# A change to a kernel

A Trainium2 kernel in Tile for eight cores. Each change is traced through the code before it is run; then its result is given, and at the end why.

## The inputs

From the reference program:

~~~python
D_MODEL = 1024
BATCH = 1
SEQ = 256
DEPTH = 2
D_A = 512
CONV_WIDTH = 3
H_B = 4
DK_B = 128
DV_B = 128
D_BK = H_B * DK_B
D_BV = H_B * DV_B
HGRN_CHUNK = 16
G_C = 4
GC_CH = 128
D_C = G_C * GC_CH
SGU_CHUNK = 128
D_FF = 2816
N_EXPERTS = 8
TOP_K = 2
D_FF_EXPERT = 2816
N_DENSE = (DEPTH + 1) // 2
N_MOE = DEPTH // 2
N_IN = 3 * D_A + 2 * D_BK + 2 * D_BV + 2 * D_C + 3 * D_MODEL
EPS = 1e-6
LB_FLOOR = 1e-30
kernel_name = "hybrid_conv_hgrn2_gmlp_moe_adaln"
_drawn_inputs = setup_float32
def setup_float32(seed: int = 0) -> dict:
    key = jax.random.key(0)
    ks = jax.random.split(key, 32)
    f32 = jnp.float32
    def nrm(k, shape, scale):
        return jax.random.normal(k, shape, f32) * scale
    return {
        "x": nrm(ks[0], (BATCH, SEQ, D_MODEL), 1.0),
        "c": nrm(ks[1], (BATCH, D_MODEL), 1.0),
        "ada_w": nrm(ks[2], (DEPTH, D_MODEL, 6 * D_MODEL), D_MODEL ** -0.5),
        "ada_b": nrm(ks[3], (DEPTH, 6 * D_MODEL), 0.02),
        "norm_mix_w": 1.0 + nrm(ks[4], (DEPTH, D_MODEL), 0.02),
        "norm_ffn_w": 1.0 + nrm(ks[5], (DEPTH, D_MODEL), 0.02),
        "w_in": nrm(ks[6], (DEPTH, D_MODEL, N_IN), D_MODEL ** -0.5),
        "conv_w": nrm(ks[7], (DEPTH, CONV_WIDTH, D_A), CONV_WIDTH ** -0.5),
        "hgrn_lb_logits": nrm(ks[8], (DEPTH, D_BK), 0.5),
        "hgrn_norm_w": 1.0 + nrm(ks[9], (DEPTH, D_BV), 0.02),
        "sgu_norm_w": 1.0 + nrm(ks[10], (DEPTH, D_C), 0.02),
        "sgu_w": nrm(ks[11], (DEPTH, G_C, SGU_CHUNK, SGU_CHUNK), SGU_CHUNK ** -0.5),
        "sgu_b": 1.0 + nrm(ks[12], (DEPTH, G_C, SGU_CHUNK), 0.1),
        "w_br_a": nrm(ks[13], (DEPTH, D_A, D_MODEL), D_A ** -0.5),
        "w_br_b": nrm(ks[14], (DEPTH, D_BV, D_MODEL), D_BV ** -0.5),
        "w_br_c": nrm(ks[15], (DEPTH, D_C, D_MODEL), D_C ** -0.5),
        "w_o": nrm(ks[16], (DEPTH, D_MODEL, D_MODEL), D_MODEL ** -0.5),
        "ffn_w1": nrm(ks[17], (N_DENSE, D_MODEL, D_FF), D_MODEL ** -0.5),
        "ffn_w3": nrm(ks[18], (N_DENSE, D_MODEL, D_FF), D_MODEL ** -0.5),
        "ffn_w2": nrm(ks[19], (N_DENSE, D_FF, D_MODEL), D_FF ** -0.5),
        "moe_router_w": nrm(ks[20], (N_MOE, D_MODEL, N_EXPERTS), D_MODEL ** -0.5),
        "moe_router_b": nrm(ks[21], (N_MOE, N_EXPERTS), 0.01),
        "moe_w1": nrm(ks[22], (N_MOE, N_EXPERTS, D_MODEL, D_FF_EXPERT), D_MODEL ** -0.5),
        "moe_w3": nrm(ks[23], (N_MOE, N_EXPERTS, D_MODEL, D_FF_EXPERT), D_MODEL ** -0.5),
        "moe_w2": nrm(ks[24], (N_MOE, N_EXPERTS, D_FF_EXPERT, D_MODEL), D_FF_EXPERT ** -0.5),
        "final_norm_w": 1.0 + nrm(ks[25], (D_MODEL,), 0.02),
    }
def setup_float32(seed=0):
    import zlib
    import numpy as np
    out = dict(_drawn_inputs(seed))
    spreads = {}
    factors = {'hgrn_lb_logits': 3.821,
     'hgrn_norm_w': 14.009,
     'sgu_norm_w': 17.71,
     'moe_router_b': 33.455,
     'final_norm_w': 7.944,
     'norm_ffn_w': 3.29}
    for name, (base, spread) in spreads.items():
        noise = np.random.default_rng([zlib.crc32(name.encode()), seed]).standard_normal(out[name].shape)
        drawn = base * np.exp(spread * noise) if base else spread * noise
        out[name] = __import__('jax').numpy.asarray(drawn.astype(out[name].dtype))
    for name, factor in factors.items():
        out[name] = (out[name] * factor).astype(out[name].dtype)
    return out
def setup_inputs():
    return {k: jnp.asarray(v).astype(jnp.bfloat16) for k, v in setup_float32(0).items()}
~~~

## The kernel

This version passes the check below. Parts that the changes do not touch are left out, as marked.

~~~python
import ml_dtypes
import numpy as np
import concourse.bass as bass
from concourse import mybir
RG = [list(range(8))]
ALL = ("core_a", "core_b", "hbm")
BF = mybir.dt.bfloat16
F32 = mybir.dt.float32
HF = mybir.dt.float16
AF = mybir.ActivationFunctionType
AL = mybir.AluOpType
EPS = 1e-6
LN_SHIFT = 38
LN_C = float(-LN_SHIFT * np.log(2.0))
def input_shard_spec():
    col = (None, None, ALL)
    return {
        "c": (None, ALL),
        "ada_w": (None, ALL, None),
        "conv_w": col,
        "hgrn_lb_logits": (None, ("core_a", "core_b")),
        "hgrn_norm_w": (None, ALL),
# ... lines 23 to 37 left out
def _consts():
# ... lines 39 to 42 left out
    for l in range(7):
        L = 1 << l
# ... lines 45 to 52 left out
    after = (s > t).astype(np.float32)
# ... lines 54 to 58 left out
NC0 = 3 * 128
NM = 9 * 128
NS = 128 + 7 * 64
def kernel(tc, ins, outs):
    nc = tc.nc
    out = outs[0]
    ins = {k: v[tuple(slice(None) for _ in v.shape)] for k, v in ins.items()}
# ... lines 66 to 68 left out
    cblob = nc.inline_tensor(_consts(), name="cblob")[:, :]
    tab = np.concatenate([np.eye(8, dtype=np.float32), np.arange(8, dtype=np.float32)[:, None]], axis=1)
    pidoh_d = nc.inline_tensor(np.tile(tab[:, None, :], (1, 128, 1)).copy(), name="pidoh")[:, :, :]
    import contextlib
    with contextlib.ExitStack() as st:
        st.enter_context(tc.manual_schedule(engines={mybir.EngineType.Activation, mybir.EngineType.SP,
                                                  mybir.EngineType.PE, mybir.EngineType.DVE}))
        P = st.enter_context(tc.sbuf_pool(name="per", bufs=1))
        W = st.enter_context(tc.sbuf_pool(name="wts", bufs=1))
        T = st.enter_context(tc.sbuf_pool(name="tmp", bufs=1))
        PS = st.enter_context(tc.psum_pool(name="ps", bufs=7))
        PW = st.enter_context(tc.psum_pool(name="pwarm", bufs=1))
        cnt = [0]
        def ps(dt=F32):
            cnt[0] += 1
            return PS.tile([128, 512 if dt == F32 else 1024], dt, name=f"ps{cnt[0]}", tag="ps")
        uid = [0]
        def tt(shape, dt, name, bufs=1):
            n = int(np.prod(shape[1:])) * (4 if dt == F32 else 2)
            uid[0] += 1
            for lim, b in ((512, 10), (1032, 9), (2048, 4), (4096, 4)):
                if 256 < n <= lim and name != "xn":
                    return T.tile(shape, dt, name=f"{name}_{uid[0]}", tag=f"t{lim}", bufs=b)
            return T.tile(shape, dt, name=f"{name}_{uid[0]}", tag=name, bufs=bufs)
        def mm(o, l, r, start, stop):
            nc.tensor.matmul(o, lhsT=l, rhs=r, start=start, stop=stop)
        def pt(shape, dt, name):
            return P.tile(shape, dt, name=name)
        RB = [pt([128, 8, 256], HF, f"RB{i}") for i in range(4)]
        RS = {n: pt(sh, F32, n) for n, sh in (("md0", [128, 8, 16]), ("md1", [128, 8, 32]), ("md2", [128, 8, 48]), ("sv0", [128, 8, 2]), ("sv1", [128, 8, 2]), ("os", [128, 8, 2]),
                                              ("st", [128, 8, 18]))}
        RW = [pt([8, 256], BF, f"row{i}") for i in range(2)]
# ... lines 101 to 113 left out
        R_sv, R_row, R_st = [RS["sv0"], RS["sv1"]], RW, RS["st"]
        def bcast(nm, dst, src, pattern="R p f -> S p R f", kind="repeat"):
            inc = cc.remote_dma_broadcast_einops(dst, src, remote_sem=sems[nm], **{kind: pattern})
            cc.wait_inc(sems[nm], inc, acquire=[dst])
        flight = []
        def dep(a, b):
            tc.add_manual_dep(a.ins, b.ins.name, mybir.DependencyInfo(mybir.DependencyClass.Sync, mybir.DependencyReason.DATA),
                              reason="paced load")
        win_us = [2.0]
        chunk_us = [1.0]
        after = [None]
        def load(dst, src):
            n = int(np.prod(dst.shape)) * 2
            us = n / (330e3 if dst.shape[-1] >= 256 or len(dst.shape) == 2 else 180e3)
            if us > chunk_us[0] and dst.shape[1] > 1:
                m = dst.shape[1] // 2
                load(dst[:, 0:m], src[:, 0:m])
                load(dst[:, m:], src[:, m:])
                return
            i = nc.sync.dma_start(out=dst, in_=src)
            if after[0] is not None:
                dep(i, after[0])
                after[0] = None
                flight.clear()
            queued = 0.0
            for j, u in reversed(flight):
                if queued >= win_us[0]:
                    dep(i, j)
                    break
                queued += u
            flight.append((i, us))
        wz = pt([128, 256], BF, "wz")
        nc.vector.memset(wz[:], 0.0)
        pwarm = PW.tile([128, 512], F32, name="pwarm")
        def warm(n):
            for _ in range(n):
                mm(pwarm[:, 0:256], wz[:, 0:128], wz[:], True, True)
# ... lines 151 to 155 left out
        ZO, YO = 40960, 90112
        def wt(shape, name, off, dt=BF):
            return W.tile(shape, dt, name=name, tag=name, offset=off)
        ada = [wt([128, 6144], "ada0", ZO), wt([128, 6144], "ada1", YO)]
# ... lines 160 to 162 left out
        VF = pt([128, 128], BF, "VF")
# ... lines 164 to 166 left out
        cst = pt([128, cblob.shape[1]], BF, "cst")
# ... lines 168 to 171 left out
        MM0 = NC0
        SM0 = NC0 + NM
        V = pt([32, 128], BF, "V")
# ... lines 175 to 184 left out
        def small_loads():
            g = nc.gpsimd
            g.dma_start(out=V[28:30, :], in_=ins["hgrn_lb_logits"])
            g.dma_start(out=V[18:24, 0:64], in_=ins["conv_w"].rearrange("l k c -> (l k) c"))
            g.dma_start(out=V[24:26, 64:128], in_=ins["hgrn_norm_w"])
            g.dma_start(out=V[26:28, 64:128], in_=ins["sgu_norm_w"])
            g.dma_start(out=V[4:5, :], in_=ins["final_norm_w"].rearrange("(o n) -> o n", o=1))
            g.dma_start(out=lbr[:], in_=ins["hgrn_lb_logits"].rearrange("(o l) d -> o l d", o=1))
            g.dma_start(out=sbr[:], in_=ins["sgu_b"].rearrange("l o t -> o l t"))
            g.dma_start(out=rbr[:], in_=ins["moe_router_b"])
        S_AB, S_AC, S_AH, S_Q, S_F, S_I, S_G, S_CU, S_CV, S_GA = 0, 512, 1024, 1536, 2048, 2560, 3072, 3584, 4096, 4608
# ... lines 196 to 198 left out
        def load_win(l):
            v = ins["w_in"][l].rearrange("(k p) n -> p k n", p=128)
            w = dict(
                T=wt([128, 8, 320], f"wT{l}", ZO + 29696),
                Q=wt([128, 8, 128], f"wQ{l}", ZO + 34816),
                A=wt([128, 8, 128], f"wA{l}", ZO + 36864),
                B=wt([128, 8, 128], f"wB{l}", ZO + 38912),
                C=wt([128, 8, 64], f"wC{l}", ZO + 40960),
                G=wt([128, 3, 8, 128], f"wG{l}", ZO + 41984),
            )
            def ld(dst, base, off, n):
                load(dst, v[:, :, bass.ds(off + base, n)])
            ld(w["T"][:, :, 0:128], S_F, hd, 128)
            ld(w["Q"][:], S_Q, hd, 128)
            ld(w["A"][:, :, 0:64], S_AC, mine, 64)
            ld(w["A"][:, :, 64:128], S_G, mine, 64)
            ld(w["T"][:, :, 128:192], S_I, oth, 64)
            ld(w["T"][:, :, 192:256], S_I, mine, 64)
            ld(w["T"][:, :, 256:320], S_CV, mine, 64)
            if l == 0:
                load(cst[:, NC0:], cblob[:, NC0:])
            def rest_bc():
                ld(w["B"][:, :, 0:64], S_AH, mine, 64)
                ld(w["B"][:, :, 64:128], S_CU, mine, 64)
                ld(w["C"][:], S_AB, mine, 64)
            def rest_g(n=3, a=0):
                for i in range(a, n):
                    ld(w["G"][:, i], S_GA + 1024 * i, own, 128)
                    if l == 0 and i == 0:
                        load(pidt[:], pidoh_d.rearrange("a p e -> (a p) e")[bass.ds(own, 128), :])
                        load(xo[:], xv[:, :, bass.ds(own, 128)])
                        load(sguw[:], ins["sgu_w"].rearrange("l o t s -> t (l o) s"))
            return w, rest_bc, rest_g
        def load_br(l):
            o = YO + (12288, 20480)[l]
            wac = wt([128, 8, 128], f"wac{l}", o)
            wb = wt([128, 8, 128], f"wb{l}", o + 2048)
            wo = wt([128, 8, 128], f"wo{l}", o + 4096)
            load(wac[0:64], ins["w_br_a"][l].rearrange("(R p) n -> p R n", p=64))
            load(wac[64:128], ins["w_br_c"][l].rearrange("(R p) n -> p R n", p=64))
            load(wb[64:128], ins["w_br_b"][l].rearrange("(R p) n -> p R n", p=64))
            load(wo[:], ins["w_o"][l].rearrange("(R p) n -> p R n", p=128))
            return wac, wb, wo
        small_loads()
        win[0], rest_bc, rest_g = load_win(0)
        rest_bc()
        rest_g()
        load(rwo[:], ins["moe_router_w"][0][bass.ds(own, 128), :])
        win_us[0] = 1.0
        load(ada[0][:, 2048:], ins["ada_w"][0, :, 2048:])
        br = {0: load_br(0)}
        f1 = wt([128, 8, 352], "f1", ZO + 12288)
        f3 = wt([128, 8, 352], "f3", ZO + 17920)
        f2 = wt([128, 3, 1024], "f2", ZO + 23552)
        def loads_b0():
            win_us[0] = 4.0
            load(f1[:], ins["ffn_w1"][0].rearrange("(k p) n -> p k n", p=128))
            load(f3[:, 0:4], ins["ffn_w3"][0, 0:512].rearrange("(k p) n -> p k n", p=128))
        def loads_m0():
            load(f3[:, 4:8], ins["ffn_w3"][0, 512:1024].rearrange("(k p) n -> p k n", p=128))
            load(f2[:, 0:2, :], ins["ffn_w2"][0, 0:256].rearrange("(j p) n -> p j n", p=128))
            load(f2[0:96, 2, :], ins["ffn_w2"][0, 256:352])
        def loads_x0():
            for i in range(6):
                load(ada[1][:, 1024 * i:1024 * i + 1024], ins["ada_w"][1, :, 1024 * i:1024 * i + 1024])
            load(rw[:], ins["moe_router_w"][0].rearrange("(k p) e -> p k e", p=128))
            win[1] = load_win(1)
        epst = pt([128, 1], F32, "epst")
        nc.vector.memset(epst[:], EPS)
        lnb = pt([128, 1], F32, "lnb")
        nc.vector.memset(lnb[:], float(1e-30 * 2.0 ** LN_SHIFT))
        mhalf = pt([128, 2], F32, "mhalf")
        nc.vector.memset(mhalf[:], -0.5)
        iota = pt([128, 256], F32, "iota")
        nc.gpsimd.iota(iota[:], pattern=[[1, 256]], base=0, channel_multiplier=0, allow_small_or_imprecise_dtypes=True)
        iotm = pt([128, 256], F32, "iotm")
        nc.gpsimd.iota(iotm[:], pattern=[[1, 256]], base=-1000, channel_multiplier=0, allow_small_or_imprecise_dtypes=True)
        identf = pt([128, 128], F32, "identf")
        identh = pt([128, 128], HF, "identh")
        one1 = pt([1, 1], BF, "one1")
        nc.vector.memset(one1[:], 1.0)
        onesf = pt([1, 128], F32, "onesf")
        nc.vector.memset(onesf[:], 1.0)
        nact = [0]
        def actset(i):
            nact[0] += 1
            nc.scalar.add_instruction(mybir.InstLoadActFuncSet(act_func_set_id=i, name=nc.get_next_instruction_name()))
        def rsqrt2(dst, src, scale, name):
            t = pt([128, 2], F32, name)
            nc.vector.tensor_scalar(t[:], src, scale, EPS, AL.mult, AL.add)
            nc.gpsimd.tensor_tensor(dst, t[:], mhalf[:], AL.pow)
        def rsqrt(dst, src, scale):
            t = tt([128, 256], F32, "lnt")
            u = t[0:src.shape[0], 0:src.shape[1]]
            nc.scalar.activation(u, src, AF.Ln, bias=epst[0:src.shape[0], :], scale=scale)
            nc.scalar.activation(dst, u, AF.Exp, scale=-0.5)
# ... lines 295 to 305 left out
        def send_mods(i, l, a, b):
            n = b - a
            pm = ps()
            for j in range(a, b):
                mm(pm[:, j - a:j - a + 1], ada[l][:, 128 * j:128 * j + 128], chl[:], True, True)
            pay = pt([128, n], F32, f"mdp{i}")
            nc.vector.tensor_copy(pay[:], pm[:, 0:n])
            bcast(f"md{i}", RS[f"md{i}"][:], pay[:])
        def recv_mods(i, l, a, b):
            t = pt([128, b - a], F32, f"mdt{i}")
            nc.vector.tensor_reduce(t[:], RS[f"md{i}"][:].rearrange("p r s -> p s r"), mybir.AxisListType.X, AL.add)
            nc.vector.tensor_tensor(mall[:, 48 * l + a:48 * l + b], t[:], vecf[:, 48 * l + a:48 * l + b], AL.add)
        def mcol(l, s, k):
            return mall[:, 48 * l + 8 * s + k:48 * l + 8 * s + k + 1]
        def scaled(w_c, l, s, dst):
            nc.vector.scalar_tensor_tensor(dst, mall[:, 48 * l + 8 * s:48 * l + 8 * s + 8], 1.0,
                                           vecf[:, w_c:w_c + 8], AL.add, AL.mult)
        xres = pt([128, 256], F32, "xres")
        vec = pt([128, 32], F32, "vec")
        lbB = pt([128, 128], F32, "lbB")
        omB = pt([128, 128], F32, "omB")
        omv = pt([128, 1], F32, "omv")
        sbB = pt([128, 2, 128], F32, "sbB")
        wsT = pt([128, 2, 128], BF, "wsT")
        cdiag = pt([64, 2, 3, 64], BF, "cdiag")
        def tab_vec():
            pv2 = ps(BF)
            nc.tensor.transpose(pv2[:, 0:32], V[:], ident[0:32, 0:32])
            nc.vector.tensor_copy(vec[:], pv2[:, 0:32])
        def tab_sb():
            psb = ps()
            mm(psb[:, 0:256], ones[0:1, :], sbr[:].rearrange("o l t -> o (l t)"), True, True)
            nc.vector.tensor_copy(sbB[:].rearrange("p l t -> p (l t)"), psb[:, 0:256])
        def tab_conv():
            for l in range(2):
                for i in range(3):
                    nc.gpsimd.tensor_scalar(cdiag[:, l, i, :], ident[0:64, 0:64], vec[0:64, 18 + 3 * l + i:19 + 3 * l + i],
                                            None, AL.mult)
        def tab_mid():
            pw_ = ps(BF)
            for l in range(2):
                nc.tensor.transpose(pw_[:, l * 128:l * 128 + 128], sguw[:, l, :], ident)
            for l in range(2):
                nc.vector.tensor_tensor(wsT[:, l, :], pw_[:, l * 128:l * 128 + 128],
                                        cst[:, MM0 + 8 * 128:MM0 + 9 * 128], AL.mult)
        lbd = pt([1, 128], F32, "lbd")
        def tab_lb0():
            nc.vector.tensor_tensor(lbd[:], lbr[:, 0, :], lbr[:, 1, :], AL.subtract)
            nc.scalar.activation(lbd[:], lbd[:], AF.Exp)
        def tab_lb1():
            nc.vector.tensor_scalar(lbd[:], lbd[:], 1.0, None, AL.add)
            lbs = pt([1, 128], F32, "lbs")
            nc.vector.reciprocal(lbs[:], lbd[:])
            pl = ps()
            mm(pl[:, 0:128], onesf[:], lbs[:], True, False)
            mm(pl[:, 128:129], lbs[:], onesf[0:1, 0:1], False, True)
            nc.vector.tensor_scalar(lbB[:], pl[:, 0:128], 1e-30, None, AL.max)
            nc.vector.tensor_scalar(omB[:], pl[:, 0:128], -1.0, 1.0, AL.mult, AL.add)
            nc.vector.tensor_scalar(omv[:], pl[:, 128:129], -1.0, 1.0, AL.mult, AL.add)
        def tab_xres():
            pxb = ps(BF)
            for c in range(2):
                nc.tensor.transpose(pxb[:, c * 128:c * 128 + 128], xo[:, c, :], ident)
            nc.vector.tensor_copy(xres[:], pxb[:, 0:256])
# ... lines 370 to 381 left out
        for c in range(2):
# ... lines 383 to 385 left out
            for k in range(8):
                o = (k % 4) * 256 + c * 128
                nc.tensor.transpose(px[k // 4][:, o:o + 128], xn0[:, c, k * 128:k * 128 + 128], identh[:])
            warm(3)
        tab_lb0()
        actset(2)
        tab_vec()
        tab_conv()
        warm(3)
        recv_mods(0, 0, 0, 16)
        A0 = pt([128, 8], F32, "A0")
# ... lines 397 to 406 left out
        def own_vecs(pairs):
            n = len(pairs)
            a = pt([128, n, 8], F32, f"ownp{pairs[0][0]}")
            for i, (o, kind, l, s, w) in enumerate(pairs):
                if kind == "A":
                    scaled(w, l, s, a[:, i, :])
                else:
                    nc.vector.tensor_copy(a[:, i, :], mall[:, 48 * l + 8 * s:48 * l + 8 * s + 8])
            nc.vector.tensor_tensor(a[:], a[:], pidoh[:, None, :].broadcast_to([128, n, 8]), AL.mult)
            o = pairs[0][0]
            nc.vector.tensor_reduce(own_t[:, o:o + n], a[:], mybir.AxisListType.X, AL.add)
        def oc(i):
            return own_t[:, i:i + 1]
        O_G10, O_G20, O_AF1, O_G11, O_G21 = range(5)
        def gate_loads(instr, fn):
            after[0] = instr
            fn()
        todo = []
        def loads_x1():
            win[1][2]()
            br[1] = load_br(1)
            todo.extend(c for q in range(3) for c in load_moe13(q))
        def loads_s1():
            for c in todo[0:7]:
                load(*c)
        def loads_b1():
            for c in todo[7:10]:
                load(*c)
        def loads_m1():
            for c in todo[10:13]:
                load(*c)
        loads_b, loads_m, loads_x = (loads_b0, loads_b1), (loads_m0, loads_m1), (loads_x0, loads_x1)
        Ax = [pt([128, 8], F32, f"Ax{i}") for i in range(2)]
        def exchange_x(l, xn, a_col, sl, ss, tset):
# ... lines 441 to 454 left out
            scaled(*a_col, Ax[l][:])
            warm(18)
            pss = ps()
            mm(pss[:, 0:256], ones[0:8, :], R_row[l][:], True, True)
            rst = tt([128, 256], HF, "rst", 2)
            rsqrt(rst[:], pss[:, 0:256], 1.0 / 1024)
            warm(14)
            if l == 1:
                actset(tset)
            h = tt([128, 8, 256], HF, "h", 2)
            hms = []
            for g in range(4):
                hm = tt([128, 2, 256], HF, "hm", 4)
                hms.append(hm)
            onact = (1, 3, 5, 7) if l == 0 else (3, 5, 7)
            nc.gpsimd.tensor_tensor(hms[3][:], R_x[l][:, 6:8, :], rst[:, None, :].broadcast_to([128, 2, 256]), AL.mult)
            for g in range(4):
                hm = hms[g]
# ... lines 473 to 482 left out
            if l == 0:
                actset(tset)
            return h
        def mixer(l, h, w, wac, wb, wo, xr, mid, gate, merge, late):
            H = lambda k, c: h[:, k, c * 128:c * 128 + 128]
            KO = (0, 4, 1, 5, 2, 6, 3, 7) if l == 0 else tuple(range(8))
            k0, k1 = KO[0], KO[-1]
            fl = lambda t: t[:].rearrange("p c d -> p (c d)")
            pTf, pq, pTr = ps(), ps(), ps()
            pk = ps(HF)
            pA, pB = ps(), ps()
            for k in KO:
                for c in range(2):
                    mm(pTf[:, c * 128:c * 128 + 128], H(k, c), w["T"][:, k, 0:128], k == k0 and c == 0, k == k1 and c == 1)
                mm(pq[:, 0:256], w["Q"][:, k, :], h[:, k, :], k == k0, k == k1)
                mm(pA[:, 0:256], w["A"][:, k, :], h[:, k, :], k == k0, k == k1)
            for c in range(2):
                for k in KO:
                    mm(pTr[:, c * 192:c * 192 + 192], H(k, c), w["T"][:, k, 128:320], k == k0, k == k1)
            sf = tt([128, 2, 128], F32, "sf")
            kt = tt([128, 2, 128], HF, "kt")
            sq_ = tt([128, 256], F32, "sigq")
            sgg = tt([128, 256], F32, "sgg")
            nc.scalar.activation(fl(sf), pTf[:, 0:256], AF.Sigmoid)
            nc.scalar.activation(sq_[:], pq[:, 0:256], AF.Sigmoid)
            nc.scalar.activation(sgg[64:128, :], pA[64:128, 0:256], AF.Sigmoid)
            actset(6)
            lf = tt([128, 2, 128], F32, "lf")
            ff = sf
            if l == 1:
                ff = tt([128, 2, 128], F32, "ff")
                nc.vector.tensor_tensor(ff[:], sf[:], omB[:, None, :].broadcast_to([128, 2, 128]), AL.mult)
                nc.vector.tensor_tensor(ff[:], ff[:], lbB[:, None, :].broadcast_to([128, 2, 128]), AL.add)
            nc.vector.tensor_scalar(kt[:], sf[:], -1.0, 1.0, AL.mult, AL.add)
            if l == 0:
                nc.scalar.activation(lf[:], sf[:], AF.Ln, bias=lnb[:], scale=float(2.0 ** LN_SHIFT))
            else:
                nc.scalar.activation(lf[:], ff[:], AF.Ln, scale=float(2.0 ** LN_SHIFT))
            for c in range(2):
                nc.tensor.transpose(pk[:, c * 128:c * 128 + 128], kt[:, c, :], identh[:])
            for k in KO:
                mm(pB[:, 0:256], w["B"][:, k, :], h[:, k, :], k == k0, k == k1)
            qb = tt([128, 256], HF, "qb")
            kb = tt([128, 256], HF, "kb")
            vb = tt([128, 2, 128], HF, "vb")
            vs = tt([128, 2, 64], F32, "vs")
            hi = tt([128, 2, 128], HF, "hi")
            nc.vector.tensor_tensor(qb[:], pq[:, 0:256], sq_[:], AL.mult)
            if l == 0:
                nc.vector.tensor_copy(kb[:], pk[:, 0:256])
            else:
                nc.vector.tensor_scalar(kb[:], pk[:, 0:256], omv[:], None, AL.mult)
            KQ = tt([128, 2, 8, 128], HF, "KQ")
            def kq(v):
                if v == 7:
                    nc.gpsimd.tensor_copy(KQ[:, 0, 7, :], kb[:, 0:128])
                    nc.vector.tensor_copy(KQ[:, 1, 7, :], qb[:, 128:256])
                    return
                L = 1 << v
                dst = KQ[:, :, v, :].rearrange("p c (b t i) -> p c b t i", t=2, i=L)
                ks = kb[:].rearrange("p (c b t i) -> p c b t i", c=2, t=2, i=L)
                qs = qb[:].rearrange("p (c b t i) -> p c b t i", c=2, t=2, i=L)
                nc.gpsimd.tensor_copy(dst[:, :, :, 0, :], ks[:, :, :, 0, :])
                nc.vector.tensor_copy(dst[:, :, :, 1, :], qs[:, :, :, 1, :])
# ... lines 547 to 551 left out
            for c in range(2):
                made = nc.scalar.activation(j64[:], pTr[:, c * 192 + 128:c * 192 + 192], AF.Square,
                                            accum_out=ssv[:, c:c + 1])
            bcast(f"sv{l}", R_sv[l][:], ssv[:])
            if l == 1:
                gate_loads(made, loads_s1)
            nc.vector.tensor_scalar(hi[:], lf[:], LN_C, None, AL.add)
            acs = tt([64, 256], F32, "acs")
            nc.scalar.activation(acs[:], pA[0:64, 0:256], AF.Copy)
            nc.vector.tensor_copy(vb[:], pr_[:, :, 0:128])
            nc.vector.tensor_copy(vs[:], pr_[:, :, 128:192])
            gs = tt([128, 256], F32, "gs")
            nc.vector.scalar_tensor_tensor(gs[64:128, :], pA[64:128, 0:256], vec[64:128, 24 + l:25 + l],
                                           sgg[64:128, :], AL.mult, AL.mult)
            pes = []
            for c in range(2):
                for g in range(2):
                    pe = ps()
                    pieces = [(0, 512, MM0 + 512 * g)] if g == 0 or c == 0 else [(0, 384, MM0 + 512), (384, 512, MM0 + 1024)]
                    for a, b, o in pieces:
                        mm(pe[:, a:b], hi[:, c, :], cst[:, o:o + b - a], True, True)
                    pes.append(pe)
            exs = []
            for i in range(4):
                ex = tt([128, 512], HF, "ex", 2)
                nc.scalar.activation(ex[:], pes[i][:], AF.Exp)
                exs.append(ex)
            bcp = tt([128, 256], F32, "bcp")
            nc.scalar.activation(bcp[:], pB[:, 0:256], AF.Copy)
            z = tt([64, 258], HF, "z")
            nc.gpsimd.memset(z[:, 0:2], 0.0)
            nc.gpsimd.tensor_tensor(z[:, 2:258], bcp[0:64, :], acs[:], AL.mult)
            def projC(ks):
                for k in ks:
                    mm(pwarm[0:64, 256:512], w["C"][:, k, :], h[:, k, :], k == k0, k == k1)
            X = tt([128, 2, 8, 128], HF, "X")
            Pm = tt([128, 2, NS], HF, "Pm")
            def xmul(i):
                c, g = divmod(i, 2)
                nc.vector.tensor_tensor(X[:, c, 4 * g:4 * g + 4, :].rearrange("p l t -> p (l t)"), exs[i][:],
                                        KQ[:, c, 4 * g:4 * g + 4, :].rearrange("p l t -> p (l t)"), AL.mult)
            OFF = (0, 320, NS)
            def right(ap, v):
                return ap.rearrange("p (b t i) -> p b t i", t=2, i=1 << v)[:, :, 1, :]
            def scores(i):
                c, g = divmod(i, 2)
                psc = ps()
                for v in (range(-1, 3), range(3, 7))[g]:
                    if v < 0:
                        mm(psc[:, 0:128], kb[:, c * 128:c * 128 + 128], qb[:, c * 128:c * 128 + 128], True, True)
                    else:
                        o = 128 + 64 * v - OFF[g]
                        mm(psc[:, o:o + 64], X[:, c, v, :], right(X[:, c, v, :], v), True, True)
                return psc
            def mask(i, psc):
                c, g = divmod(i, 2)
                a, b = OFF[g], OFF[g + 1]
                nc.vector.tensor_tensor(Pm[:, c, a:b], psc[:, 0:b - a], cst[:, SM0 + a:SM0 + b], AL.mult)
            def outs_(c, vc, st):
                o = po[:, c * 128:c * 128 + 128]
                mm(o, vc, Pm[:, c, 0:128], st, False)
                for v in range(7):
                    mm(right(o, v), vc, Pm[:, c, 128 + 64 * v:192 + 64 * v], False, v == 6)
            projC(KO[0:4])
            xmul(0)
            s0 = scores(0)
            projC(KO[4:8])
            xmul(1)
            s1 = scores(1)
            mask(0, s0)
            for k in KO:
                mm(pwarm[:, 0:256], w["G"][:, 0, k, :], h[:, k, :], k == k0, k == k1)
            ab = tt([64, 256], F32, "ab")
            nc.scalar.activation(ab[:], pwarm[0:64, 256:512], AF.Copy)
            xmul(2)
            mask(1, s1)
            s2 = scores(2)
            po = ps()
            outs_(0, vb[:, 0, :], True)
            mid()
            xmul(3)
            s3 = scores(3)
            pcx = ps()
            mm(pcx[:, 0:128], X[:, 0, 7, :], X[:, 1, 7, :], True, True)
            Pc = tt([128, 128], HF, "Pc")
            nc.scalar.activation(Pc[:], pcx[:, 0:128], AF.Copy)
            svr = tt([128, 2], F32, "svr")
            rsv = pt([128, 2], F32, f"rsv{l}")
            nc.vector.tensor_reduce(svr[:], R_sv[l][:].rearrange("p r c -> p c r"), mybir.AxisListType.X, AL.add)
            mask(2, s2)
            rsqrt(rsv[:], svr[:], 1.0 / 512)
            mask(3, s3)
            mm(po[:, 128:256], vb[:, 0, :], Pc[:], True, False)
            outs_(1, vb[:, 1, :], False)
            vn = tt([128, 2, 64], HF, "vn")
            pm = ps()
            for i in range(3):
                mm(pm[0:64, 0:256], cdiag[:, l, i, :], z[:, 2 - i:258 - i], i == 0, i == 2)
            for c in range(2):
                nc.vector.tensor_scalar(vn[:, c, :], vs[:, c, :], rsv[:, c:c + 1], None, AL.mult)
                mm(pm[64:128, c * 128:c * 128 + 128], vn[:, c, :], wsT[:, l, :], True, True)
            osq = tt([128, 256], BF, "osq")
            nc.scalar.activation(osq[:], po[:, 0:256], AF.Square)
            pos_ = ps()
            mm(pos_[:, 0:256], ones, osq[:], True, True)
            mx = tt([128, 256], F32, "mx")
            nc.vector.scalar_tensor_tensor(mx[64:128, :].rearrange("p (c t) -> p c t", c=2),
                                           pm[64:128, 0:256].rearrange("p (c t) -> p c t", c=2), vec[64:128, 26 + l:27 + l],
                                           sbB[64:128, l:l + 1, :].broadcast_to([64, 2, 128]), AL.mult, AL.add)
            yac = tt([128, 256], HF, "yac")
            nc.vector.tensor_tensor(yac[64:128, :], bcp[64:128, :], mx[64:128, :], AL.mult)
# ... lines 663 to 666 left out
            og = tt([128, 256], F32, "og")
            nc.vector.tensor_tensor(og[64:128, :], po[64:128, 0:256], gs[64:128, :], AL.mult)
            yb = tt([128, 256], HF, "yb")
            made = nc.vector.tensor_tensor(yb[64:128, :], og[64:128, :], orst[64:128, :], AL.mult)
            bcast(f"b{l}", R_b[l][64:128], yb[64:128, :])
            gate_loads(made, loads_b[l])
            actset(2)
            sgt = tt([128, 3, 256], HF, "sgt")
            nc.scalar.activation(sgt[:, 0, :], pwarm[:, 0:256], AF.Sigmoid)
            for i in (2, 1):
                pG = ps()
                for k in KO:
                    mm(pG[:, 0:256], w["G"][:, i, k, :], h[:, k, :], k == k0, k == k1)
                nc.scalar.activation(sgt[:, i, :], pG[:, 0:256], AF.Sigmoid)
            actset(6)
            warm(8)
            gate()
            pa, pcc, pb = ps(), ps(), ps()
            for R in range(8):
# ... lines 686 to 711 left out
        QT = (0, 5, 10, 16, 22)
        QO = (0, 20480, 40960, 65536)
        def load_moe13(q):
            n = 128 * (QT[q + 1] - QT[q])
            t = wt([128, 2, 8, n], f"mq{q}", QO[q])
            mq.append(t)
            todo = []
            for k in range(0, 8, 2):
                for d, nm in enumerate(("moe_w1", "moe_w3")):
                    v = ins[nm][0, 0].rearrange("(k p) n -> p k n", p=128)
                    todo.append((t[:, d, k:k + 2, :], v[:, k:k + 2, 128 * QT[q]:128 * QT[q] + n]))
            return todo
        m2 = []
        w2v = ins["moe_w2"][0, 0].rearrange("(j p) n -> p j n", p=128)
        def load_moe2(i):
            t = wt([128, 2, 1024], f"m2_{i}", YO + 4096 * i if i < 5 else 4096 * (i - 5))
            m2.append(t)
            load(t[:], w2v[:, 2 * i:2 * i + 2, :])
        def late0():
            recv_mods(1, 0, 16, 48)
            own_vecs([(O_G10, "g", 0, 2, 0), (O_G20, "g", 0, 5, 0)])
            tab_xres()
        def mid0():
            tab_mid()
            tab_sb()
        def merge0():
            send_mods(1, 0, 16, 48)
# ... lines 739 to 757 left out
        for g in range(4):
            p = ps()
            for i in range(2):
                R = 2 * g + i
# ... lines 762 to 783 left out
        def gate1():
            nc.vector.tensor_scalar(rwA[:], rwo[:], oc(O_AF1), None, AL.mult)
            nc.vector.tensor_copy(shl[:, 0, :], mall[:, 72:80])
            nc.vector.tensor_tensor(shl[:, 1, :], mall[:, 72:80], shl[:, 0, :], AL.subtract)
            nc.vector.tensor_copy(shb[:], shl[:].rearrange("p t k -> p (t k)")[:, :, None].broadcast_to([128, 16, 128]))
        def late1():
            prc = ps()
            for i in range(16):
                mm(prc[:, 0:8], shb[:, i, :], rw[:, i % 8, :], i == 0, False)
            mm(prc[:, 0:8], ones[0:1, :], rbr[:], False, True)
            nc.vector.tensor_copy(rcst[:], prc[:, 0:8])
# ... lines 795 to 812 left out
        def loads_moe():
            for c in todo[13:]:
                load(*c)
            for c in load_moe13(3):
                load(*c)
            for i in range(5):
                load_moe2(i)
# ... lines 820 to 847 left out
        def select(pas):
            for c in range(2):
                nc.vector.tensor_scalar(Sel[:, c, :], iotm[:, pas * 128:pas * 128 + 128], pown[:, c:c + 1],
                                        rst2[:, c:c + 1], AL.is_equal, AL.mult)
        xg = tt([128, 8, 128], HF, "xg")
        GK = (0, 4, 1, 5, 2, 6, 3, 7)
# ... lines 854 to 867 left out
        GT = [wt([128, 8, 256], f"GT{i}", YO + 20480 + 4096 * i, HF) for i in range(2)]
# ... lines 869 to 875 left out
        def tables_a():
            idf = pt([128, 2, 2], F32, "idf")
            nc.vector.tensor_copy(idf[:], idx[:, :, 0:2])
            dl = pt([128, 2], F32, "dl")
            nc.vector.tensor_tensor(dl[:], top[:, :, 0], top[:, :, 1], AL.subtract)
            nc.scalar.activation(th[:], dl[:], AF.Tanh, scale=0.5)
            io8 = iota[:, None, 0:8].broadcast_to([128, 2, 8])
            for i in range(2):
                nc.vector.tensor_tensor(o12[:, i], io8, idf[:, :, i:i + 1].broadcast_to([128, 2, 8]), AL.is_equal)
            nc.vector.tensor_tensor(mskb[:], o12[:, 0], o12[:, 1], AL.add)
# ... lines 886 to 904 left out
        def gt_sel(pas, R, eng):
            gs_ = tt([128, 2, 128], HF, "gsel", 3)
            for c in range(2):
                io = iotm[:, pas * 128:pas * 128 + 128]
                eng.tensor_scalar(gs_[:, c, :], io, pos[:, c, R:R + 1], gate[:, c, R:R + 1], AL.is_equal, AL.mult)
            gsels[R] = gs_
        def gt_put(pas, R):
            pg = ps(HF)
            for c in range(2):
                nc.tensor.transpose(pg[:, c * 128:c * 128 + 128], gsels[R][:, c, :], identh[:])
            nc.scalar.activation(GT[pas][:, R, :], pg[:, 0:256], AF.Copy)
        act = tt([128, 22, 128], HF, "act")
        def up(wq, o, j, n, act):
            p = ps()
            for i in range(n):
                for d in range(2):
                    for k in GK:
                        mm(p[:, i * 256 + d * 128:i * 256 + d * 128 + 128], wq[:, d, k, o + i * 128:o + i * 128 + 128],
                           xg[:, k, :], k == 0, k == 7)
            pv_ = p[:, 0:256 * n].rearrange("p (i d t) -> p i d t", d=2, t=128)
            s1 = tt([128, 2, 128], F32, "ms1")
            nc.scalar.activation(s1[:, 0:n, :], pv_[:, :, 0, :], AF.Silu)
            nc.vector.tensor_tensor(act[:, j:j + n, :], pv_[:, :, 1, :], s1[:, 0:n, :], AL.mult)
# ... lines 928 to 946 left out
        py = [ps(), ps()]
# ... lines 948 to 1026 left out
~~~

## The check

Each version is built for the chip and then run in the instruction-level simulator with its race detector on. The run must end, and the outputs must be finite and agree with the reference within bounds. A version can fail by a data race, a semaphore race, a deadlock, NaN or inf, wrong values, a read of memory that it has not written, or a refusal by the build. The simulator fills memory that was never written with NaN and refuses most reads of bytes that still belong to an earlier tile. Tile gives a tile its slot at its first write; tiles of one tag take their slots in the order in which the code first writes them, while other ready work may be reordered; a deadlock over slots is found when the kernel is built. The race detector takes semaphore waits and drains, with what follows from them, as order. Queue order serves between TensorE's matmuls and transposes, except in the row-tile case below; on another engine it does not order a compute instruction's write after an earlier compute instruction's read, whatever the distance. It also counts as data races, when nothing orders them, two engines on one PSUM bank and 32-partition quadrant, reads included; two matmuls from different row tiles of one tiling mode into one bank and quadrant; and two Pool instructions in which different Q7 cores both read or both write the same 16 partitions, the cores being counted from each operand's start partition. A wait on an engine's compute instruction covers its earlier compute instructions. Most reads of SBUF or PSUM bytes last written under another tensor's name are refused, padding included.

## Change 1, to the kernel above

~~~diff
--- before.py
+++ after.py
@@ -210,13 +210,13 @@
                 load(dst, v[:, :, bass.ds(off + base, n)])
             ld(w["T"][:, :, 0:128], S_F, hd, 128)
             ld(w["Q"][:], S_Q, hd, 128)
+            if l == 0:
+                load(cst[:, NC0:], cblob[:, NC0:])
             ld(w["A"][:, :, 0:64], S_AC, mine, 64)
             ld(w["A"][:, :, 64:128], S_G, mine, 64)
             ld(w["T"][:, :, 128:192], S_I, oth, 64)
             ld(w["T"][:, :, 192:256], S_I, mine, 64)
             ld(w["T"][:, :, 256:320], S_CV, mine, 64)
-            if l == 0:
-                load(cst[:, NC0:], cblob[:, NC0:])
             def rest_bc():
                 ld(w["B"][:, :, 0:64], S_AH, mine, 64)
                 ld(w["B"][:, :, 64:128], S_CU, mine, 64)
@@ -229,7 +229,7 @@
                         load(xo[:], xv[:, :, bass.ds(own, 128)])
                         load(sguw[:], ins["sgu_w"].rearrange("l o t s -> t (l o) s"))
             return w, rest_bc, rest_g
-        def load_br(l):
+        def load_br(l, between=None):
             o = YO + (12288, 20480)[l]
             wac = wt([128, 8, 128], f"wac{l}", o)
             wb = wt([128, 8, 128], f"wb{l}", o + 2048)
@@ -237,6 +237,8 @@
             load(wac[0:64], ins["w_br_a"][l].rearrange("(R p) n -> p R n", p=64))
             load(wac[64:128], ins["w_br_c"][l].rearrange("(R p) n -> p R n", p=64))
             load(wb[64:128], ins["w_br_b"][l].rearrange("(R p) n -> p R n", p=64))
+            if between is not None:
+                between()
             load(wo[:], ins["w_o"][l].rearrange("(R p) n -> p R n", p=128))
             return wac, wb, wo
         small_loads()
@@ -245,8 +247,7 @@
         rest_g()
         load(rwo[:], ins["moe_router_w"][0][bass.ds(own, 128), :])
         win_us[0] = 1.0
-        load(ada[0][:, 2048:], ins["ada_w"][0, :, 2048:])
-        br = {0: load_br(0)}
+        br = {0: load_br(0, lambda: load(ada[0][:, 2048:], ins["ada_w"][0, :, 2048:]))}
         f1 = wt([128, 8, 352], "f1", ZO + 12288)
         f3 = wt([128, 8, 352], "f3", ZO + 17920)
         f2 = wt([128, 3, 1024], "f2", ZO + 23552)
@@ -266,7 +267,9 @@
         epst = pt([128, 1], F32, "epst")
         nc.vector.memset(epst[:], EPS)
         lnb = pt([128, 1], F32, "lnb")
-        nc.vector.memset(lnb[:], float(1e-30 * 2.0 ** LN_SHIFT))
+        nc.vector.memset(lnb[:], float(2.0 ** -LN_SHIFT))
+        lnc = pt([128, 1], F32, "lnc")
+        nc.vector.memset(lnc[:], LN_C)
         mhalf = pt([128, 2], F32, "mhalf")
         nc.vector.memset(mhalf[:], -0.5)
         iota = pt([128, 256], F32, "iota")
@@ -335,7 +338,7 @@
         def tab_sb():
             psb = ps()
             mm(psb[:, 0:256], ones[0:1, :], sbr[:].rearrange("o l t -> o (l t)"), True, True)
-            nc.vector.tensor_copy(sbB[:].rearrange("p l t -> p (l t)"), psb[:, 0:256])
+            nc.scalar.activation(sbB[:].rearrange("p l t -> p (l t)"), psb[:, 0:256], AF.Copy)
         def tab_conv():
             for l in range(2):
                 for i in range(3):
@@ -388,7 +391,6 @@
                 nc.tensor.transpose(px[k // 4][:, o:o + 128], xn0[:, c, k * 128:k * 128 + 128], identh[:])
             warm(3)
         tab_lb0()
-        actset(2)
         tab_vec()
         tab_conv()
         warm(3)
@@ -459,8 +461,6 @@
             rst = tt([128, 256], HF, "rst", 2)
             rsqrt(rst[:], pss[:, 0:256], 1.0 / 1024)
             warm(14)
-            if l == 1:
-                actset(tset)
             h = tt([128, 8, 256], HF, "h", 2)
             hms = []
             for g in range(4):
@@ -488,50 +488,80 @@
             KO = (0, 4, 1, 5, 2, 6, 3, 7) if l == 0 else tuple(range(8))
             k0, k1 = KO[0], KO[-1]
             fl = lambda t: t[:].rearrange("p c d -> p (c d)")
-            pTf, pq, pTr = ps(), ps(), ps()
+            pTf, pq = ps(), ps()
             pk = ps(HF)
-            pA, pB = ps(), ps()
+            pes = [ps() for _ in range(4)]
             for k in KO:
                 for c in range(2):
                     mm(pTf[:, c * 128:c * 128 + 128], H(k, c), w["T"][:, k, 0:128], k == k0 and c == 0, k == k1 and c == 1)
+            for k in KO:
                 mm(pq[:, 0:256], w["Q"][:, k, :], h[:, k, :], k == k0, k == k1)
-                mm(pA[:, 0:256], w["A"][:, k, :], h[:, k, :], k == k0, k == k1)
-            for c in range(2):
-                for k in KO:
-                    mm(pTr[:, c * 192:c * 192 + 192], H(k, c), w["T"][:, k, 128:320], k == k0, k == k1)
-            sf = tt([128, 2, 128], F32, "sf")
+            def projA(ks):
+                for k in ks:
+                    mm(pA[:, 0:256], w["A"][:, k, :], h[:, k, :], k == k0, k == k1)
+            S = float(2.0 ** -LN_SHIFT)
+            P0 = slice(64, 128)
+            def ex_neg(src, name, p=slice(0, 128)):
+                e = tt([128, 256], F32, "E" + name)
+                nc.scalar.activation(e[p, :], src, AF.Exp, scale=-1.0)
+                return e
+            def floor_(e, p=slice(0, 128)):
+                nc.vector.tensor_scalar(e[p, :], e[p, :], 1e30, None, AL.min)
+            def ln1(e, name, p=slice(0, 128)):
+                t = tt([128, 256], F32, "L" + name)
+                nc.scalar.activation(t[p, :], e[p, :], AF.Ln, bias=lnb[p, :], scale=S)
+                return t
+            def sig(t, name, p=slice(0, 128)):
+                o = tt([128, 256], F32, "S" + name)
+                nc.scalar.activation(o[p, :], t[p, :], AF.Exp, bias=lnc[p, :], scale=-1.0)
+                return o
             kt = tt([128, 2, 128], HF, "kt")
-            sq_ = tt([128, 256], F32, "sigq")
-            sgg = tt([128, 256], F32, "sgg")
-            nc.scalar.activation(fl(sf), pTf[:, 0:256], AF.Sigmoid)
-            nc.scalar.activation(sq_[:], pq[:, 0:256], AF.Sigmoid)
-            nc.scalar.activation(sgg[64:128, :], pA[64:128, 0:256], AF.Sigmoid)
-            actset(6)
-            lf = tt([128, 2, 128], F32, "lf")
-            ff = sf
+            hi = tt([128, 2, 128], HF, "hi")
+            ef = ex_neg(pTf[:, 0:256], "f")
+            pA = ps()
+            projA(KO[0:4])
+            floor_(ef)
+            l1 = ln1(ef, "f")
+            sf = sig(l1, "f")
             if l == 1:
-                ff = tt([128, 2, 128], F32, "ff")
-                nc.vector.tensor_tensor(ff[:], sf[:], omB[:, None, :].broadcast_to([128, 2, 128]), AL.mult)
-                nc.vector.tensor_tensor(ff[:], ff[:], lbB[:, None, :].broadcast_to([128, 2, 128]), AL.add)
-            nc.vector.tensor_scalar(kt[:], sf[:], -1.0, 1.0, AL.mult, AL.add)
-            if l == 0:
-                nc.scalar.activation(lf[:], sf[:], AF.Ln, bias=lnb[:], scale=float(2.0 ** LN_SHIFT))
+                et = tt([128, 2, 128], F32, "et")
+                nc.vector.tensor_tensor(et[:], ef[:].rearrange("p (c d) -> p c d", c=2),
+                                        lbB[:, None, :].broadcast_to([128, 2, 128]), AL.mult)
+                l2 = ln1(et[:].rearrange("p c d -> p (c d)"), "t")
+                nc.vector.tensor_scalar(fl(kt), sf[:], -1.0, 1.0, AL.mult, AL.add)
+                nc.vector.tensor_tensor(fl(hi), l2[:], l1[:], AL.subtract)
             else:
-                nc.scalar.activation(lf[:], ff[:], AF.Ln, scale=float(2.0 ** LN_SHIFT))
+                nc.vector.tensor_scalar(fl(hi), l1[:], -1.0, LN_C, AL.mult, AL.add)
+                nc.vector.tensor_scalar(fl(kt), sf[:], -1.0, 1.0, AL.mult, AL.add)
+            eq_ = ex_neg(pq[:, 0:256], "q")
+            floor_(eq_)
+            sq_ = sig(ln1(eq_, "q"), "q")
             for c in range(2):
                 nc.tensor.transpose(pk[:, c * 128:c * 128 + 128], kt[:, c, :], identh[:])
-            for k in KO:
-                mm(pB[:, 0:256], w["B"][:, k, :], h[:, k, :], k == k0, k == k1)
+            for c in range(2):
+                for g in range(2):
+                    pieces = [(0, 512, MM0 + 512 * g)] if g == 0 or c == 0 else [(0, 384, MM0 + 512), (384, 512, MM0 + 1024)]
+                    for a, b, o in pieces:
+                        mm(pes[2 * c + g][:, a:b], hi[:, c, :], cst[:, o:o + b - a], True, True)
+            exs = []
+            for i in range(4):
+                ex = tt([128, 512], HF, "ex", 4)
+                nc.scalar.activation(ex[:], pes[i][:], AF.Exp)
+                exs.append(ex)
+            projA(KO[4:8])
             qb = tt([128, 256], HF, "qb")
             kb = tt([128, 256], HF, "kb")
             vb = tt([128, 2, 128], HF, "vb")
             vs = tt([128, 2, 64], F32, "vs")
-            hi = tt([128, 2, 128], HF, "hi")
-            nc.vector.tensor_tensor(qb[:], pq[:, 0:256], sq_[:], AL.mult)
             if l == 0:
                 nc.vector.tensor_copy(kb[:], pk[:, 0:256])
             else:
                 nc.vector.tensor_scalar(kb[:], pk[:, 0:256], omv[:], None, AL.mult)
+            nc.vector.tensor_tensor(qb[:], pq[:, 0:256], sq_[:], AL.mult)
+            pTr, pB = ps(), ps()
+            for c in range(2):
+                for k in KO:
+                    mm(pTr[:, c * 192:c * 192 + 192], H(k, c), w["T"][:, k, 128:320], k == k0, k == k1)
             KQ = tt([128, 2, 8, 128], HF, "KQ")
             def kq(v):
                 if v == 7:
@@ -555,32 +585,14 @@
             bcast(f"sv{l}", R_sv[l][:], ssv[:])
             if l == 1:
                 gate_loads(made, loads_s1)
-            nc.vector.tensor_scalar(hi[:], lf[:], LN_C, None, AL.add)
+            nc.scalar.activation(vb[:], pr_[:, :, 0:128], AF.Copy)
+            eg = ex_neg(pA[P0, 0:256], "g", P0)
             acs = tt([64, 256], F32, "acs")
             nc.scalar.activation(acs[:], pA[0:64, 0:256], AF.Copy)
-            nc.vector.tensor_copy(vb[:], pr_[:, :, 0:128])
-            nc.vector.tensor_copy(vs[:], pr_[:, :, 128:192])
-            gs = tt([128, 256], F32, "gs")
-            nc.vector.scalar_tensor_tensor(gs[64:128, :], pA[64:128, 0:256], vec[64:128, 24 + l:25 + l],
-                                           sgg[64:128, :], AL.mult, AL.mult)
-            pes = []
-            for c in range(2):
-                for g in range(2):
-                    pe = ps()
-                    pieces = [(0, 512, MM0 + 512 * g)] if g == 0 or c == 0 else [(0, 384, MM0 + 512), (384, 512, MM0 + 1024)]
-                    for a, b, o in pieces:
-                        mm(pe[:, a:b], hi[:, c, :], cst[:, o:o + b - a], True, True)
-                    pes.append(pe)
-            exs = []
-            for i in range(4):
-                ex = tt([128, 512], HF, "ex", 2)
-                nc.scalar.activation(ex[:], pes[i][:], AF.Exp)
-                exs.append(ex)
+            nc.scalar.activation(vs[:], pr_[:, :, 128:192], AF.Copy)
             bcp = tt([128, 256], F32, "bcp")
-            nc.scalar.activation(bcp[:], pB[:, 0:256], AF.Copy)
             z = tt([64, 258], HF, "z")
             nc.gpsimd.memset(z[:, 0:2], 0.0)
-            nc.gpsimd.tensor_tensor(z[:, 2:258], bcp[0:64, :], acs[:], AL.mult)
             def projC(ks):
                 for k in ks:
                     mm(pwarm[0:64, 256:512], w["C"][:, k, :], h[:, k, :], k == k0, k == k1)
@@ -612,23 +624,26 @@
                 mm(o, vc, Pm[:, c, 0:128], st, False)
                 for v in range(7):
                     mm(right(o, v), vc, Pm[:, c, 128 + 64 * v:192 + 64 * v], False, v == 6)
-            projC(KO[0:4])
             xmul(0)
             s0 = scores(0)
-            projC(KO[4:8])
+            for k in KO:
+                mm(pB[:, 0:256], w["B"][:, k, :], h[:, k, :], k == k0, k == k1)
+            nc.scalar.activation(bcp[:], pB[:, 0:256], AF.Copy)
+            nc.gpsimd.tensor_tensor(z[:, 2:258], bcp[0:64, :], acs[:], AL.mult)
             xmul(1)
             s1 = scores(1)
             mask(0, s0)
-            for k in KO:
-                mm(pwarm[:, 0:256], w["G"][:, 0, k, :], h[:, k, :], k == k0, k == k1)
-            ab = tt([64, 256], F32, "ab")
-            nc.scalar.activation(ab[:], pwarm[0:64, 256:512], AF.Copy)
+            floor_(eg, P0)
+            lg_ = ln1(eg, "g", P0)
+            sgg = sig(lg_, "g", P0)
             xmul(2)
             mask(1, s1)
             s2 = scores(2)
+            projC(KO)
+            ab = tt([64, 256], F32, "ab")
+            nc.scalar.activation(ab[:], pwarm[0:64, 256:512], AF.Copy)
             po = ps()
             outs_(0, vb[:, 0, :], True)
-            mid()
             xmul(3)
             s3 = scores(3)
             pcx = ps()
@@ -641,6 +656,7 @@
             mask(2, s2)
             rsqrt(rsv[:], svr[:], 1.0 / 512)
             mask(3, s3)
+            mid()
             mm(po[:, 128:256], vb[:, 0, :], Pc[:], True, False)
             outs_(1, vb[:, 1, :], False)
             vn = tt([128, 2, 64], HF, "vn")
@@ -650,6 +666,9 @@
             for c in range(2):
                 nc.vector.tensor_scalar(vn[:, c, :], vs[:, c, :], rsv[:, c:c + 1], None, AL.mult)
                 mm(pm[64:128, c * 128:c * 128 + 128], vn[:, c, :], wsT[:, l, :], True, True)
+            gs = tt([128, 256], F32, "gs")
+            nc.vector.scalar_tensor_tensor(gs[64:128, :], pA[64:128, 0:256], vec[64:128, 24 + l:25 + l],
+                                           sgg[64:128, :], AL.mult, AL.mult)
             osq = tt([128, 256], BF, "osq")
             nc.scalar.activation(osq[:], po[:, 0:256], AF.Square)
             pos_ = ps()
@@ -672,14 +691,12 @@
             gate_loads(made, loads_b[l])
             actset(2)
             sgt = tt([128, 3, 256], HF, "sgt")
-            nc.scalar.activation(sgt[:, 0, :], pwarm[:, 0:256], AF.Sigmoid)
-            for i in (2, 1):
-                pG = ps()
+            for i in range(3):
+                pG = pwarm if i == 0 else ps()
                 for k in KO:
                     mm(pG[:, 0:256], w["G"][:, i, k, :], h[:, k, :], k == k0, k == k1)
                 nc.scalar.activation(sgt[:, i, :], pG[:, 0:256], AF.Sigmoid)
             actset(6)
-            warm(8)
             gate()
             pa, pcc, pb = ps(), ps(), ps()
             for R in range(8):
~~~

### Trace

1. The diff, in order.
 - `load_win`: the `cst[:, NC0:]` load moves ahead of the `A`, `I` and `CV` loads.
 - `load_br`: a `between` hook puts the `ada[0][:, 2048:]` load before `wo`.
 - `lnb` becomes 2^-38; new `lnc` [128,1] F32 holds `LN_C`.
 - `tab_sb`: the PSUM read of `psb` goes from DVE to ACT.
 - `actset(2)` and the l == 1 `actset(tset)` are dropped.
 - Mixer head: sigmoids become Exp, min, Ln, Exp; `pes` and `exs` come earlier, `pA` is split, `pTr` and `pB` come later. Tags `ps` (7), `t1032` (9), `t512` (10).
 - Mixer middle: `vb`, `vs` go to ACT; `pB`, `projC`, `mid()`, `gs` and G0 move.
 - Tail: G0 goes into the `sgt` loop; `warm(8)` is dropped.

2. Loads. `load` only adds `dep(i, j)` with j earlier in `flight`, so a reordered list still points backwards. `after[0]` is None at this time. Addresses: `wo0` is at YO+12288+4096 for 2048 bytes, and `ada0` at ZO for 12288 bytes, which ends where `f1` (ZO+12288) starts. Nothing new overlaps. `load_br(1)` gets `between=None`. Closed.

3. Numbers, layer 0. With e = exp(-x), `ln1` gives ln(2^-38·e + 2^-38) = ln(1+e) − 38 ln 2. `sig` gives exp(−t + `LN_C`) with `LN_C` = −38 ln 2, hence 1/(1+e). `hi` = −t + `LN_C` = −ln(1+e), which is ln of the sigmoid, as `lf + LN_C` was. The sign and the shift agree.

4. Numbers, layer 1. f = lb + (1−lb)/(1+e) = (1 + lb·e)/(1+e). `et` is e·lb, `l2` is ln(1+lb·e) − 38 ln 2, and `hi = l2 - l1` loses the shift. `kt` is still 1 − sf, and `kb` still multiplies by `omv`. Could e overflow? `floor_` clamps at 1e30, and exp(-x) needs x below about −88 to overflow; the projections have normalised inputs and weights scaled by `D_MODEL ** -0.5`. Cancelling a shift of about 26 in F32 costs some 2e-6, below the fp16 rounding of `hi`.

5. Activation tables. Does Ln or Exp run under a set without it? `actset(6)` already preceded Ln and Exp inside the old mixer. Layer 1's mixer now inherits the set under which `rsqrt(rst...)` runs Ln and Exp. Layer 0's follows `tab_lb0`, which runs Exp; the set load before it is on left-out lines. The Trainium skill says that a set exists holding both exp and ln, and that a missing function gives a wrong result without a fault. Sigmoid now occurs only for `sgt`, after `actset(2)`. The printed order is consistent; layer 0's starting set is not printed.

6. PSUM slots. First writes: pTf 1, pq 2, pA 3, pk 4, pes 5 to 8, pTr 9, psc0 10, pB 11, psc1 12, psc2 13, po 14, then s3, pcx, `mid`'s tiles, pm, pos_. `pA` now lives until `gs`. The eighth, pes[3], needs a slot: pTf is freed by `ex_neg(pTf...)`, earlier on ACT and independent of `pes`. pTr needs one: pq is freed by `qb`, written before the pTr matmuls, and `qb` needs `sq_`, which precedes `exs` on ACT.
 Question: does psc0, seven after pA, wait for pA's own slot? That would be a cycle, since `gs` follows the masks on DVE. The allocator takes any free slot. The old code checks it in `t1032`: sf, sq_, sgg, lf, acs, gs(6), ex 7 to 10, bcp 11, z 12, ab 13, lnt 14, mx 15 (printed tiles). A strict rotation of 9 would make `mx` wait for `gs`, whose last read `og` comes after `mx`; that version builds. So slots are not rotated, and only live counts matter.

7. Live PSUM counts. At psc0: pA, pTr at most (pes freed by `exs`, pk by `kb`, pTr by `vs`). At pB: pA, psc0, pB. At s3: pA, psc2, po, psc3, with psc1 freed by `mask(1, s1)`. With pcx, five; `mask(2)`, `mask(3)` and `Pc` precede `mid()`, whose layer-0 pw_ and psb then bring four. Layer 1's `mid` is not printed. At pm: pA, po, pm. No wait runs forward.

8. SBUF tag `t1032`. Layer 1 writes Ef, Lf, Sf, et, Lt, Eq, Lq, Sq, ex0: nine. ex1 needs one back: Ef is free after `et`, which is before `hi`, which the pes matmuls need. Layer 0 writes Ef, Lf, Sf, Eq, Lq, Sq, ex0 to ex3: ten, with Ef free after `ln1`. Later live: ex0 to ex3, Eg, acs, z, bcp is eight; acs dies at the z product and ex0 and ex1 at their `xmul`, before Lg and Sg. At `ab`: ex3, z, bcp, Sg, ab, with a dying ex2. `t512` still holds kt, hi, qb, kb, vb, vs, osq, yac, yb, and `t4096` still h, KQ, X, Pm. `lnc` adds 4 bytes before padding; the total cannot be formed and growth is small.

9. PSUM bank conflicts. `pA` gets two accumulating spans, KO[0:4] then KO[4:8], with start only at k0; matmuls between them go to other banks, so no other group clears its bits. Readers: `eg` and `acs` on ACT, then `gs` on DVE. `gs` needs `sgg`, written by ACT after both, so that wait covers them. `pq`: ACT `eq_`, then DVE `qb` behind `sq_`. `pTr` is read by ACT in the printed lines only. Closed by those data waits.

10. `pwarm`. `projC(KO)` writes [0:64, 256:512], `ab` on ACT reads it, and G0 now starts in columns 0:256 of the same bank after that. Does the G0 start clear anything needed? projC is finished by then. Is G0 ordered behind `ab`? Columns differ, but Tile serialises two engines on one bank of a tensor, and the chain G0, `sgt` after `yb` is later anyway. G0 is then read by Sigmoid before later PE writes to that bank. An unseen `warm` between could only hit columns not yet carrying G0.

11. Partial tiles. Eg, Lg and Sg are written on partitions 64:128 only, and `floor_`, `ln1`, `sig` and `gs` read `P0` only. `bias=lnb[p, :]` and `lnc[p, :]` match these partitions. `gs` has one PSUM input and SBUF operands at 64. `z` is split as before: memset of columns 0:2 and a Pool product from `bcp` and `acs`, all starting at partition 0, both in SBUF.

12. Moved readers. `mid()` comes after `mask(3, s3)` yet before `vn` uses `wsT` and before `mx` uses `sbB`; ACT's write of `sbB` is waited for by DVE. `po` stays one bank: `outs_(0)` is complete when the second half starts with start=True, as printed before. The `exs` and `KQ` writes precede `xmul(0)`. `lf`, `ff` and `gs` have no printed reader ahead of their new place; lines 547 to 551 are left out, but must define `pr_`, `ssv` and `j64`.

13. Weighing. No printed line gives a cycle, an unordered access or an unwritten read. The riskiest change is `pA` held until `gs` while eleven more tiles pass through the seven slots; the live counts of step 7 and the free-slot evidence of step 6 close it. The remaining doubt lies in left-out lines (layer 1's `mid`, the starting activation set). The forecast is a pass.

Verdict before the run: it passes the check (chance of passing: 80 in 100).

### Result

The version passed the check.

## Why change 1 passed

A near version read memory that it had not written, or went out of bounds:

~~~text
concourse.bass_interp.WorkerFailure: Worker process crashed during simulation: 1 (exit code 1), 2 (exit code 1), 3 (exit code 1), 4 (exit code 1), 5 (exit code 1), 6 (exit code 1), 7 (exit code 1), 8 (exit code 1)
Worker 1 raised RuntimeError: Attempt to read data for psum tensor ps16_378 (id: 17) accessed memory that's potentially conflicting with
- ps8_370 (line 84, id: 9)
(The other workers' errors are in this exception's `raised`, and on stderr.)
~~~

From that version to this one (the hunks that bear on the fault; 3 others are left out):

~~~diff
--- before.py
+++ after.py
@@ -492,5 +492,4 @@
             pk = ps(HF)
             pes = [ps() for _ in range(4)]
-            pA, pTr, pB = ps(), ps(), ps()
             for k in KO:
                 for c in range(2):
@@ -562,4 +559,8 @@
                 nc.vector.tensor_scalar(kb[:], pk[:, 0:256], omv[:], None, AL.mult)
             nc.vector.tensor_tensor(qb[:], pq[:, 0:256], sq_[:], AL.mult)
+            pTr, pB = ps(), ps()
+            for c in range(2):
+                for k in KO:
+                    mm(pTr[:, c * 192:c * 192 + 192], H(k, c), w["T"][:, k, 128:320], k == k0, k == k1)
             KQ = tt([128, 2, 8, 128], HF, "KQ")
             def kq(v):
@@ -589,12 +590,8 @@
             acs = tt([64, 256], F32, "acs")
             nc.scalar.activation(acs[:], pA[0:64, 0:256], AF.Copy)
-            lg_ = ln1(eg, "g", P0)
-            sgg = sig(lg_, "g", P0)
+            nc.scalar.activation(vs[:], pr_[:, :, 128:192], AF.Copy)
             bcp = tt([128, 256], F32, "bcp")
-            nc.scalar.activation(bcp[:], pB[:, 0:256], AF.Copy)
-            nc.scalar.activation(vs[:], pr_[:, :, 128:192], AF.Copy)
             z = tt([64, 258], HF, "z")
             nc.gpsimd.memset(z[:, 0:2], 0.0)
-            nc.gpsimd.tensor_tensor(z[:, 2:258], bcp[0:64, :], acs[:], AL.mult)
             def projC(ks):
                 for k in ks:
@@ -632,7 +629,12 @@
             for k in KO:
                 mm(pB[:, 0:256], w["B"][:, k, :], h[:, k, :], k == k0, k == k1)
+            nc.scalar.activation(bcp[:], pB[:, 0:256], AF.Copy)
+            nc.gpsimd.tensor_tensor(z[:, 2:258], bcp[0:64, :], acs[:], AL.mult)
             xmul(1)
             s1 = scores(1)
             mask(0, s0)
+            floor_(eg, P0)
+            lg_ = ln1(eg, "g", P0)
+            sgg = sig(lg_, "g", P0)
             xmul(2)
             mask(1, s1)
~~~

The easiest break is the late `pB`. Its projection now runs after `scores(0)`, so every reader of `pB` must come later in the code. In the passing version `nc.scalar.activation(bcp[:], pB[:, 0:256], AF.Copy)` directly follows the `mm(pB[:, 0:256], ...)` loop, and the `z` product and `yac`, which read `bcp`, come after that.

The near version had the same loop after `scores(0)`, but issued the `bcp` copy up beside `acs`, ahead of any write to `pB`. The names fit. Its `ps()` calls ran pTf, pq, pk, four pes, pA, pTr, pB, so `pB` is the eighth call after `pq`, and the message pairs `ps16` with `ps8`. `pTf` and `pTr` are eight calls apart too, so the names alone do not choose. The code does: `pB` is the one tile whose printed reader stands ahead of its write. The near version's `pTr` matmuls are not printed, but the hunk headers show a net loss of two lines between the first two hunks, which fits an added `pA = ps()` and a three-line `pTr` loop taken from ahead of its readers. With `pB` as the tile read, the distance of eight makes `pq` the earlier owner; the message does not give the source names.

The deciding rule is the check's: most reads of bytes last written under another tensor's name are refused. Tile can order a reader only behind writes already traced. Moving the `ps()` calls alone would not have cured this, since a slot is given at first write; that variant was not run.

On a chip. No chip run of this version is shown, and a pass in the simulator leaves that open.

The trace in hindsight. The forecast was right. No single step decided it: steps 6 to 8 ruled out a slot cycle, and step 13 concluded from them. The ordering that the near version broke was never tested. Step 7 lists `pB` only as a live tile, step 11 takes `bcp` as given, and step 12 checks moved readers without naming the copy from `pB`.

Step 13 is false in "eleven more tiles": from `pk` to `pm`, layer 0's printed lines first write sixteen tiles after `pA` and before `gs` (pk, four pes, pTr, psc0, pB, psc1, psc2, po, psc3, pcx, pw_, psb, pm). Step 12 is wrong to give `lf` and `ff` a "new place": the diff removes both tiles, and only `gs` moves.

The pass settles, for this check, the doubts over the starting activation set and layer 1's `mid()`. Step 5 rested on left-out lines for the former, step 7 for the latter.

To carry over. When a change moves a matmul group later than its old place, list each reader of that PSUM tile and check that it follows the group in code order; moving only the tile's `ps()` call does not order anything.
